# A change to a kernel

A Trainium2 kernel in raw Bass. Each change is traced through the code before it is run; then its result is given, and at the end why.

## The inputs

From the reference program:

~~~python
D_MODEL = 1024
BATCH = 1
SEQ = 1024
DEPTH = 1
DEC_BATCH = 8
DEC_SEQ = 4
PAST_LEN = 1024
PAGE_SIZE = 128
D_MIX = D_MODEL
D_A = D_MIX // 2
A_GROUPS = 8
A_GDIM = D_A // A_GROUPS
CHUNK = 128
D_B = D_MIX - D_A
NSA_HEADS = 8
HEAD_DIM = D_B // NSA_HEADS
NSA_KV_HEADS = 2
HPG = NSA_HEADS // NSA_KV_HEADS
KV_DIM = NSA_KV_HEADS * HEAD_DIM
CMP_LEN = 32
CMP_STRIDE = 16
CMP_HID = 2 * HEAD_DIM
SEL_BLOCK = 64
SEL_TOP = 16
WINDOW = 512
QBLOCK = 128
REL_BUCKETS = 32
REL_MAX_DIST = 128
MEM_LEN = 256
XA_HEADS = 4
XA_HEAD_DIM = D_MODEL // XA_HEADS
D_FF = 2816
CONV_W = 3
D_IN = 2 * D_A + D_B + 6 * KV_DIM + 3 * NSA_HEADS
NORM_EPS = 1e-6
NEG_INF = -1e30
FORCE_BONUS = 1e4
kernel_name = 'nsa_gmlp_hybrid_step'
~~~

The reference program's inputs, by name, type and shape:

~~~text
x_prompt: float32 [1, 1024, 1024]
x_sample: float32 [8, 4, 1024]
mem_prompt: float32 [1, 256, 1024]
cache_cmp_k: float32 [1, 80, 128, 2, 64]
cache_cmp_v: float32 [1, 80, 128, 2, 64]
cache_sel_k: float32 [1, 80, 128, 2, 64]
cache_sel_v: float32 [1, 80, 128, 2, 64]
cache_win_k: float32 [1, 8, 512, 2, 64]
cache_win_v: float32 [1, 8, 512, 2, 64]
cache_mem_k: float32 [1, 8, 256, 4, 256]
cache_mem_v: float32 [1, 8, 256, 4, 256]
state_conv: float32 [1, 8, 2, 2816]
page_table: int32 [8, 8]
g_mix: float32 [1, 1024]
w_in: float32 [1, 1024, 2328]
w_s: float32 [1, 8, 128, 128]
b_s: float32 [1, 8, 128]
ln_v_g: float32 [1, 512]
ln_v_b: float32 [1, 512]
w_cmp1_k: float32 [1, 32, 64, 128]
b_cmp1_k: float32 [1, 128]
w_cmp2_k: float32 [1, 128, 64]
b_cmp2_k: float32 [1, 64]
pe_cmp_k: float32 [1, 32, 64]
w_cmp1_v: float32 [1, 32, 64, 128]
b_cmp1_v: float32 [1, 128]
w_cmp2_v: float32 [1, 128, 64]
b_cmp2_v: float32 [1, 64]
pe_cmp_v: float32 [1, 32, 64]
rel_bias: float32 [32, 8]
g_a: float32 [1, 512]
g_b: float32 [1, 512]
w_o: float32 [1, 1024, 1024]
g_xa: float32 [1, 1024]
g_mem: float32 [1, 1024]
w_xq: float32 [1, 1024, 1024]
w_mk: float32 [1, 1024, 1024]
w_mv: float32 [1, 1024, 1024]
w_xo: float32 [1, 1024, 1024]
g_ffn: float32 [1, 1024]
w_up: float32 [1, 1024, 2816]
w_gate: float32 [1, 1024, 2816]
conv_w: float32 [1, 3, 2816]
conv_b: float32 [1, 2816]
w_down: float32 [1, 2816, 1024]
g_final: float32 [1024]
~~~

## The kernel

This version passes the check below. Parts that the changes do not touch are left out, as marked.

~~~python
import math
from contextlib import ExitStack
import numpy as np
import concourse.bass as bass
from concourse import mybir
F32 = mybir.dt.float32
F32R = mybir.dt.float32r
I32 = mybir.dt.int32
ALU = mybir.AluOpType
ACT = mybir.ActivationFunctionType
AX = mybir.AxisListType
P = 128
D = 1024
KD = D // P
SEQ = 1024
NS, TS = 8, 4
T = SEQ + NS * TS
TILES = SEQ // P + 1
SROWS = NS * TS
FREE3 = T // 3
DA = 512
AG, AGD = 8, 64
# ... lines 23 to 26 left out
NCMP = PAST // CS - 1
# ... lines 28 to 37 left out
TMW = 2 * DA + 2 * KV + 3 * H
VECS, VECW = 2048, 768
STRS, STRW = 1920, 640
O_HT = 0
O_W = O_HT + KD * T
BIG = O_W + KD * TMW + 64
O_M = 0
O_FM = O_M + TILES * D
O_VT = O_FM + 8 * T
O_TMP = O_VT + TILES * 2 * KV
O_CP = O_TMP + 2 * D
TOP = O_CP + 63 + 128 + 504 + 1024 + 1
def rows_of(t):
    return P if t < TILES - 1 else SROWS
class Chain:
    def __init__(self, eng, sem):
        self.eng, self.sem, self.n = eng, sem, 0
    def __call__(self, ins):
        self.n += 1
        ins.then_inc(self.sem, 1)
        self.eng.wait_ge(self.sem, self.n)
PIECES = [(0, FREE3), (FREE3, 2 * FREE3), (2 * FREE3, T)]
class FeatureNorm:
    def __init__(self, nc, K, tag, x, gain, pieces, sq, root, bank, adds=3, chunks=KD):
        S = K.sem
        self.chunks, self.halves = chunks, chunks // 4
        self.nc, self.K, self.x, self.gain, self.pieces, self.sq, self.r, self.bank, self.adds = \
            nc, K, x, gain, pieces, sq, root, bank, adds
        self.squared, self.summed, self.total, self.std = (S(f"{tag}_{n}") for n in ("squares", "sums", "total", "std"))
        self.rstd, self.scaled, self.linked = (S(f"{tag}_{n}") for n in ("rstd", "scaled", "dve"))
# ... lines 68 to 113 left out
def gather(sp, K, half, name, first=0, count=NS // 2):
# ... lines 115 to 124 left out
def gating_operands(K, I):
    tmp = K.top[:, O_TMP:O_TMP + 2 * D]
    cp = K.top[:, O_CP:TOP]
    ws = tmp[:, 2 * DA:].rearrange("p (g t) -> p g t", g=AG)
# ... lines 129 to 133 left out
def mixer_parts(nc):
    WR = TMW - 2 * DA
    with ExitStack() as mem:
        sb = lambda name, shape, side="left": mem.enter_context(nc.sbuf_tensor(name, shape, F32R, side=side))
# ... lines 138 to 140 left out
        sb("mix_pad_big", [P, BIG - 2 * KD * T], "right")
        low, high = sb("mix_x_low", [P, KD, T], "right"), sb("mix_x_high", [P, KD, T], "right")
        wr = sb("mix_w_rest", [P, 2, KD, WR])
        sb("mix_pad_u", [P, TILES * DA - 2 * KD * WR])
        late = sb("mix_w_late", [P, 2, 2, KD, P])
        sb("mix_pad_v", [P, TILES * DA - 4096])
        wv = sb("mix_w_v", [P, 2, KD, DA])
    return high, low, wv, wr, early, late
def output_parts(nc):
    with ExitStack() as mem:
        sb = lambda name, shape: mem.enter_context(nc.sbuf_tensor(name, shape, F32R))
        x3_high, x3_low = sb("out_x_high", [P, 4, T]), sb("out_x_low", [P, 4, T])
        sb("out_pad", [P, O_VT - 8 * T])
# ... lines 154 to 161 stand in the diff
    WR = TMW - 2 * DA
    CHUNKS = 4 + KD
    L = VECS + VECW
    high, low, wv, wr, early, late = K.mix_parts
    rstd = K.big[:, O_HT + 2 * KD * T:O_HT + 2 * KD * T + T]
    x, m, fm, vt = K.x_all, K.top[:, O_M:O_FM], K.top[:, O_FM:O_VT], K.top[:, O_VT:O_TMP]
    tmp, cp = K.top[:, O_TMP:O_TMP + 2 * D], K.top[:, O_CP:TOP]
    v_at = TILES * DA
    wv_landing = [a.rearrange("p (k n) -> p k n", k=2) for a in (tmp[:, 0:1024], tmp[:, 1024:2048], vt[:, 0:1024], vt[:, 1024:2048])]
# ... lines 171 to 173 left out
    lng, lnb = tmp[:, 0:DA], tmp[:, DA:2 * DA]
    ws = tmp[:, 2 * DA:].rearrange("p (g t) -> p g t", g=AG)
# ... lines 176 to 191 left out
    f_high, f_low, done, taken, u_made = S("fm_w_high"), S("fm_w_low"), S("fm_product"), S("fm_taken"), S("u_made")
    oh_came, product, rows, stored = S("bias_came"), S("bias_product"), S("bias_rows"), S("bias_dram")
    cuts = [(a, min(a + 512, L)) for a in range(0, L, 512)]
    def landing(i):
# ... lines 196 to 203 left out
    with nc.Block() as block:
        @block.sync
        def _(sp):
            def weights(i):
                if i in (2, 3, 4, 5) or i >= 8:
                    sp.wait_ge(f_low, i - 1)
                sp.dma_start(landing(i), I["w_fm"][i]).then_inc(f_came[i % 2 + (2 if i >= 6 else 0)], 16)
# ... lines 211 to 218 left out
            sp.dma_start(K.ident[:, :], I["ident"]).then_inc(small_came, 16)
# ... lines 220 to 238 left out
            sp.wait_ge(rest_taken, 2 * TILES)
            sp.dma_start(O["vt"].rearrange("t p n -> p t n"), K.VT[:, 0:8, :]).then_inc(K.out_sem, 16)
            sp.dma_start(O["vt_s"], K.VT[:SROWS, 8, :]).then_inc(K.out_sem, 16)
            sp.wait_ge(v_ready, 3)
            sp.dma_start(O["gmlp_v"], K.V[:SROWS, TILES - 1, :]).then_inc(K.out_sem, 16)
# ... lines 244 to 247 left out
            sp.wait_ge(done, 3)
            weights(6)
            weights(7)
            sp.wait_ge(done, 18)
# ... lines 252 to 260 left out
            for v in range(2):
                sp.dma_start(O["win_old"][v], I["win_old"][v][:, TS:WIN, :]).then_inc(K.out_sem, 16)
            sp.wait_ge(done, 3 * CHUNKS)
# ... lines 264 to 267 left out
        def _(pool):
# ... lines 269 to 271 left out
            for i in range(CHUNKS):
                pool.wait_ge(f_high, i + 1)
                nc.gpsimd.tensor_tensor(part(i, 1), landing(i), part(i, 0), ALU.subtract).then_inc(f_low, 1)
        @block.tensor
        def _(pe):
# ... lines 277 to 344 left out
            for i in range(CHUNKS):
                for p, (a, b) in enumerate(PIECES):
# ... lines 347 to 350 left out
                    elif p == 0:
                        pe.wait_ge(*((uv_taken, TILES) if i == 0 else (rest_taken, 2 * TILES)))
# ... lines 353 to 559 left out
    w2, pe_t, b1, b2k, b2v, _ = K.cmp_small
    for to, of in [(w2[v], I["w_cmp2"][v]) for v in range(2)] + [(pe_t[v], I["pe_cmp"][v]) for v in range(2)] + \
                  [(b1, I["b_cmp1"]), (b2k, I["b2k"]), (b2v, I["b2v"].to_broadcast([P, P]))]:
        sp.dma_start(to, of).then_inc(K.cmp_came, 16)
def compress_phase(nc, K, I, O):
    S = K.sem
# ... lines 566 to 573 left out
    first, hidden, second, out, biased = S("cmp_first"), S("cmp_hidden"), S("cmp_second"), S("cmp_out"), S("cmp_bias")
    pe_w1, summed, vch = S("cmp_pe_product"), S("cmp_pe_sums"), S("cmp_dve")
    terms = [ar[:, o:o + 2048].rearrange("p (q h) -> p q h", h=P) for o in (16384, 8192)]
# ... lines 577 to 581 left out
    with nc.Block() as block:
# ... lines 583 to 629 left out
        def _(act):
            for n, (v, half) in enumerate(rounds):
# ... lines 632 to 637 left out
                if half is None:
                    made = K.bank[2 * (n % 2)][:, 0:m]
                    to = hid[n % 2][:, 0:m]
                else:
                    made = hidden_columns(n).rearrange("p g (n c) -> p g n c", n=4)[:, :, :, 0:NCMP]
# ... lines 643 to 709 left out
    for to, of in [(K.big[:, O_HT + 12288:O_HT + 12288 + I["oh_s"].shape[1]], I["oh_s"]), (dq, I["dq"]), (gm, I["gmat"]),
                   (mn, I["mask_new"]), (mw, I["mask_win"]), (ovl[:NCMP], I["overlap"]), (jj, I["jidx"])] + \
                  [(t4[32 * q:32 * q + 32, :], I["rel_bias"]) for q in range(4)]:
        sp.dma_start(to, of).then_inc(K.sample_came, 16)
    for half in range(2):
# ... lines 715 to 717 left out
def sample_attention(nc, K, I):
    S = K.sem
# ... lines 720 to 725 left out
    qbd = ar[:, a + 512:a + 768].rearrange("p (n r) -> p n r", n=NS)
    OS = K.sample_o
    imp, eq = ar[:, a + 940:a + 957], ar[:, a + 960:a + 974]
    st = ar[:, a + 990:a + 1010]
# ... lines 730 to 737 left out
    o_turned, o_done = S("sa_o_turned"), S("sa_o_done")
# ... lines 739 to 926 left out
def prompt_attention(nc, K, I):
    S = K.sem
    ar = K.big[:, O_HT:BIG]
    first = K.first_strips
# ... lines 931 to 935 left out
    pt = [x.rearrange("p (b n) -> p b n", b=14) for x in (K.top[:, O_TMP:O_TMP + 1792], ar[:, 15488:17280])]
# ... lines 937 to 940 left out
    turned, copied, pv, o_taken = S("pa_turned"), S("pa_turned_taken"), S("pa_pv"), S("pa_o_taken")
# ... lines 942 to 1113 left out
def mix_output(nc, K, I, O, mkt, mv, qx):
    S = K.sem
    M, FM = K.top[:, O_M:O_FM], K.top[:, O_FM:O_VT]
    in_high, in_low = K.mix_parts[0], K.mix_parts[1]
    x3_high, x3_low, w_high, w_low = K.out_parts[:4]
    xg = K.memory
    landing = [FM[:, 6336 + D * u:6336 + D * (u + 1)] for u in range(2)]
# ... lines 1121 to 1137 left out
    w_came, w_split, w_made = [S(f"out_w{u}") for u in range(2)], S("out_w_high"), S("out_w_low")
# ... lines 1139 to 1142 left out
    BANKS = [(0, 1, 6), (7, 2, 3)]
# ... lines 1144 to 1154 left out
    with nc.Block() as block:
# ... lines 1156 to 1175 left out
        def _(act):
# ... lines 1177 to 1193 left out
            for s in range(STEPS + 2):
# ... lines 1195 to 1198 left out
                if s >= 2:
# ... lines 1200 to 1202 left out
                    nc.scalar.activation(in_high[:, k:k + 4, a:b], x[:, :, a:b], ACT.Copy).then_inc(ht_high, 1)
# ... lines 1204 to 1222 left out
            for p, (a, b) in enumerate(PIECES):
                act.wait_ge(total, p + 1)
                nc.scalar.activation(acc[:, a:b], K.bank[4 + p % 2][:, 0:b - a], ACT.Sqrt, bias=K.eps[:, 0:1], scale=1.0 / D).then_inc(std, 1)
# ... lines 1226 to 1228 left out
        def _(dve):
            def low_weights(n):
                dve.wait_ge(w_split, n + 1)
                if n == 1:
                    dve.wait_ge(mem_done, 15)
                nc.vector.tensor_tensor(w_low[:, n % 2], landing[n % 2], w_high[:, n % 2], ALU.subtract).then_inc(w_made, 1)
            def x_lows(c):
                h, l = x_part(c)
                dve.wait_ge(x_high, c + 1)
                nc.vector.scalar_tensor_tensor(l, K.XT[:, c, :], K.gains[:, 2, c:c + 1], h, ALU.mult, ALU.subtract).then_inc(x_low, 1)
# ... lines 1239 to 1244 left out
            for s in range(STEPS + 2):
# ... lines 1246 to 1250 left out
                if s >= 2:
# ... lines 1252 to 1254 left out
                    nc.vector.tensor_tensor(in_low[:, k:k + 4, a:b], x[:, :, a:b], in_high[:, k:k + 4, a:b], ALU.subtract).then_inc(ht_low, 1)
                for i in TAKES.get(s, ()):
                    dve.wait_ge(mem_inverted, 1)
                    dve.wait_ge(mem_done, i + 1)
                    nc.vector.tensor_tensor(mkt[:, i, :], K.bank[i % 6][:, 0:MEM], mem_r, ALU.mult).then_inc(mk_taken, 1)
# ... lines 1260 to 1264 left out
            for c in range(KD):
                for x, (a, b) in enumerate(PIECES):
                    dve.wait_ge(wo_done, 3 * c + x + 1)
                    nc.vector.tensor_tensor(K.XT[:, c, a:b], K.bank[BANKS[c % 2][x]][:, 0:b - a], K.XT[:, c, a:b], ALU.add).then_inc(added, 1)
# ... lines 1269 to 1283 left out
            for c in range(KD):
                for x, (a, b) in enumerate(PIECES):
                    dve.wait_ge(q_done, 3 * c + x + 1)
                    nc.vector.tensor_tensor(qx[:, c, a:b], K.bank[BANKS[c % 2][x]][:, 0:b - a], acc[:, a:b], ALU.mult).then_inc(q_taken, 1)
# ... lines 1288 to 1290 left out
        def _(pe):
# ... lines 1292 to 1302 left out
            def terms(n, k, x, high, low):
                a, b = PIECES[x]
                ws = slice(k * P, (k + 1) * P)
                for m, (wt, h) in enumerate(((w_high, high), (w_high, low), (w_low, high))):
                    last = nc.tensor.matmul(K.bank[BANKS[n % 2][x]][:, 0:b - a], wt[:, n % 2, ws], h[:, a:b],
                                            start=k + m == 0, stop=k == KD - 1 and m == 2)
                return last
# ... lines 1310 to 1363 left out
            for n in range(KD + 1, N):
                pe.wait_ge(w_made, n + 1)
                for x in range(3):
                    bank_free(n, x)
                    for k in range(KD):
                        last = terms(n, k, x, *x_part(k))
# ... lines 1370 to 1372 left out
class CrossSample:
    def __init__(self, K):
        S = K.sem
        top, big = K.top, K.big
        slot = lambda place, o: place[:, o:o + 2048]
        near = [slot(top, o) for o in (4160, 6208, O_FM + 4096, O_FM + 6144, O_FM + 8192, O_FM + 10240)]
        after = [slot(top, o) for o in (0, 2048, O_FM, O_FM + 2048)]
        keys = near[:3] + near[5:] + after[2:] + near[:2]
        values = near[3:5] + after[:2] + [near[2], near[5]] + after[:2]
# ... lines 1382 to 1388 stand in the diff
    def load_keys(self, sp, I, n):
# ... lines 1390 to 1396 stand in the diff
    pt = [w[:, 2048 + 1024 * b:2048 + 1024 * (b + 1)].rearrange("p (b n) -> p b n", b=8) for b in range(2)]
    st = [w[:, 4096 + 16 * b:4096 + 16 * (b + 1)] for b in range(2)]
    n = SEQ // P
    scores, neg, exps, probs = S("xp_scores"), S("xp_negmax"), S("xp_exp"), S("xp_probs")
    turned, taken, pv, o_taken, vch = S("xp_turned"), S("xp_turned_taken"), S("xp_pv"), S("xp_o_taken"), S("xp_dve")
    with nc.Block() as block:
        @block.sync
        def _(sp):
            for n in range(4):
# ... lines 1406 to 1411 stand in the diff
        @block.tensor
        def _(pe):
            def score(t):
                if t >= 2:
                    pe.wait_ge(exps, XH * (t - 1))
                for h in range(XH):
                    for k in range(2):
                        last = nc.tensor.matmul(K.bank[2 * (t % 2) + h // 2][:, (h % 2) * MEM:(h % 2 + 1) * MEM],
                                                qx[:, 2 * h + k, t * P:(t + 1) * P], mkt[:, 2 * h + k, :],
# ... lines 1421 to 1431 left out
            def out(t):
                for b in range(2):
                    pe.wait_ge(taken, 2 * t + b + 1)
                    if t:
                        pe.wait_ge(o_taken, 2 * (t - 1) + b + 1)
# ... lines 1437 to 1453 left out
        def _(dve):
# ... lines 1455 to 1471 left out
            dve.wait_ge(sample.zeroed, 1)
            for c in range(KD):
                nc.vector.tensor_copy(sample.qbd[:, c, :, 4 * (c // 2):4 * (c // 2) + 4],
                                      qx[:, c, SEQ:T].rearrange("p (n q) -> p n q", n=NS)).then_inc(sample.q_ready, 1)
# ... lines 1476 to 1487 left out
        def _(act):
            def exp(t):
# ... lines 1490 to 1493 left out
                for h in range(XH):
                    nc.scalar.activation(px[t % 2][:, h, :], K.bank[2 * (t % 2) + h // 2][:, (h % 2) * MEM:(h % 2 + 1) * MEM],
                                         ACT.Exp, bias=m[:, 4 + h:5 + h], scale=XHD ** -0.5,
                                         accum_out=m[:, 8 + h:9 + h]).then_inc(exps, 1)
            def out(t):
                for b in range(2):
                    act.wait_ge(pv, 2 * t + b + 1)
                    nc.scalar.activation(K.HT[:, 4 * b:4 * b + 4, t * P:(t + 1) * P],
                                         K.bank[6 + b][:, :].rearrange("p (c n) -> p c n", c=4), ACT.Copy).then_inc(o_taken, 1)
            exp(0)
            exp(1)
            for t in range(n):
                if t:
                    out(t - 1)
# ... lines 1508 to 1522 stand in the diff
            for n in range(2, 4):
                sample.load_values(sp, I, n)
            for n in range(4, 6):
                sample.load_keys(sp, I, n)
            for n in range(6, NS):
                sp.wait_ge(k_used, n - 5)
                sample.load_keys(sp, I, n)
            for n in range(4, 6):
                sp.wait_ge(k_used, n - 1)
                sample.load_values(sp, I, n)
# ... lines 1533 to 1542 stand in the diff
                    pe.wait_ge(exps, half)
                for c in range(KD):
                    for x in range(4):
                        n = 4 * half + x
                        if c == 0:
                            pe.wait_ge(k_came[n], 16)
                        last = nc.tensor.matmul(K.bank[0][32 * x:32 * x + 32, 0:MEM], qbd[:, c, n, :], kr[n][:, c, :],
                                                start=c == 0, stop=c == KD - 1)
                        if c == KD - 1:
                            last.then_inc(k_used, 1)
                pe.wait_ge(probs, half + 1)
                for m in range(2):
# ... lines 1555 to 1560 stand in the diff
                            n = 4 * half + x
                            if b + m == 0:
                                pe.wait_ge(v_came[n], 16)
                            last = nc.tensor.matmul(K.bank[2 + b][32 * x:32 * x + 32, :], pt[:, m, 32 * x:32 * x + 32],
# ... lines 1565 to 1581 stand in the diff
                nc.vector.tensor_scalar(st[:, 1:2], st[:, 0:1], -(XHD ** -0.5), None, ALU.mult).then_inc(neg, 1)
                dve.wait_ge(exps, half + 1)
                link(nc.vector.reciprocal(st[:, 3:4], st[:, 2:3]))
# ... lines 1585 to 1613 stand in the diff
    landing = sb("ff_weights", [P, 2, D])
    sq = sb("ff_squares", [P, KD, FREE3])
    w_high = sb("ff_weights_high", [P, 2, D], F32R)
    w_low = sb("ff_weights_low", [P, 2, D], F32R, side="right")
    a_high, a_low = sb("ff_act_high", [P, SLOTS, T], F32R, side="right"), sb("ff_act_low", [P, SLOTS, T], F32R, side="right")
    d_landing = sb("ff_down", [P, D], side="right")
    d_high, d_low = sb("ff_down_high", [P, 2, D], F32R, side="right"), sb("ff_down_low", [P, 2, D], F32R, side="right")
    ext, ct = sb("ff_row", [P, 1074], side="right")[:, :], sb("ff_conv", [P, T], side="right")[:, :]
    cpt = sb("ff_small", [P, 848], side="right")
    root = [K.x_tail[:, 256:608], K.x_tail[:, 608:960], sb("ff_root", [P, FREE3], side="right")[:, :]]
    prev = cpt[:, 0:FC * 16].rearrange("p (c n) -> p c n", c=FC)
    co = cpt[:, 352:352 + FC * 18].rearrange("p (c n) -> p c n", c=FC)
    cwb = cpt[:, 752:752 + FC * 4].rearrange("p (c n) -> p c n", c=FC)
# ... lines 1627 to 1640 stand in the diff
    act_made, act_split, act_low = S("ff_act"), S("ff_act_high_made"), S("ff_act_low_made")
    d_came, d_split, d_low_made = S("ff_down_came"), S("ff_down_high_made"), S("ff_down_low_made")
    down_done, down_taken = S("ff_down_product"), S("ff_down_taken")
    norm = FeatureNorm(nc, K, "fin", K.XT, K.gains[:, 5, :], ENDS, [sq], root[:2], K.bank[5])
# ... lines 1645 to 1650 stand in the diff
    def down_place(c):
        if c >= FC - 2:
            return w_high[:, c % 2, :], w_low[:, c % 2, :]
        return d_high[:, c % 2, :], d_low[:, c % 2, :]
    parts = [(p, c, c + (4 if p < E else 2)) for p in range(E + 1) for c in range(0, KD, 4 if p < E else 2)]
    with nc.Block() as block:
        @block.sync
        def _(sp):
            for n in range(2, KD):
                sp.wait_ge(low_done[n % 2], n // 2)
                sp.dma_start(landing[:, n % 2], I["w_xo"][n]).then_inc(came[n % 2], 16)
# ... lines 1662 to 1668 stand in the diff
            for c in range(1, FC + 1):
                for x, name in enumerate(("w_up", "w_gate")):
                    if c < FC:
                        sp.wait_ge(low_done[x], XB + c)
                        sp.dma_start(landing[:, x], I[name][c]).then_inc(came[x], 16)
# ... lines 1674 to 1679 left out
            sp.dma_start(O["conv"], co).then_inc(K.out_sem, 16)
            for n, (p, c, e) in enumerate(parts):
                a, b = ENDS[p]
                sp.wait_ge(norm.scaled, n + 1)
                sp.dma_start(O["y"][:, c:e, a:b], K.XT[:, c:e, a:b]).then_inc(K.out_sem, 16)
            sp.wait_ge(K.out_sem, 16 * K.outs(1 + len(parts)))
        @block.gpsimd
        def _(pool):
            def weights(s, c):
                pool.wait_ge(w_split[s], XB + c + 1)
                nc.gpsimd.tensor_tensor(w_low[:, s], landing[:, s], w_high[:, s], ALU.subtract).then_inc(low_done[s], 1)
            def down(c):
                pool.wait_ge(d_split, c + 1)
                h, l = down_place(c)
                nc.gpsimd.tensor_tensor(l, d_landing[:, :], h, ALU.subtract).then_inc(d_low_made, 1)
            def activation(c):
                pool.wait_ge(act_split, c + 1)
                nc.gpsimd.tensor_tensor(a_low[:, c % SLOTS], ct, a_high[:, c % SLOTS], ALU.subtract).then_inc(act_low, 1)
# ... lines 1698 to 1710 left out
        def _(pe):
            def products(c, s, x):
                a, b = PIECES[x]
                for k in range(KD):
                    ws = slice(k * P, (k + 1) * P)
# ... lines 1716 to 1719 left out
            def up_and_gate(c):
                for s, (done, taken) in enumerate(((up_done, up_taken), (gate_done, act_made))):
                    pe.wait_ge(low_done[s], XB + c + 1)
# ... lines 1723 to 1725 left out
                    last.then_inc(done, 1)
# ... lines 1727 to 1735 left out
            def down(g):
                pe.wait_ge(act_low, 2 * g + 2)
                pe.wait_ge(d_low_made, 2 * g + 2)
                for p in range(3):
                    for o in range(KD):
# ... lines 1741 to 1743 left out
                        down_part(K.bank[6 + n % 2], PIECES[p], o, (2 * g, 2 * g + 1), True, True).then_inc(down_done, 1)
            def last_down():
# ... lines 1746 to 1765 left out
                pe.wait_ge(end_sum, 2)
                a, b = ENDS[E]
                for n, c in enumerate((0, 4, 5, 6, 7)):
                    if c:
                        pe.wait_ge(end_sq, c + 1)
                    last = nc.tensor.matmul(K.bank[5][:, 0:b - a], K.ones[:, :], sq[:, c, 0:b - a], start=n == 0, stop=n == 4)
                last.then_inc(norm.total, 1)
            def terms(bank, slot, x, k, high, low):
                a, b = PIECES[x]
                ws = slice(k * P, (k + 1) * P)
                for m, (wt, h) in enumerate(((w_high, high), (w_high, low), (w_low, high))):
                    last = nc.tensor.matmul(K.bank[bank][:, 0:b - a], wt[:, slot, ws], h[:, k, a:b],
                                            start=k + m == 0, stop=k == KD - 1 and m == 2)
                return last
            def spread(p, bank):
                a, b = PIECES[p]
# ... lines 1782 to 1790 stand in the diff
                        last = terms(BANKS[n % 2][x], n % 2, x, k, xo_high, xo_low)
                    last.then_inc(xo_done, 1)
            pe.wait_ge(low_done[0], XB + 1)
            pe.wait_ge(added, 3 * (KD - 1))
            for k in range(KD):
                pe.wait_ge(low_made, k + 1)
                for x in range(3):
                    last = terms(x, 0, x, k, high, low)
            last.then_inc(up_done, 1)
            pe.wait_ge(added, PRODUCTS)
# ... lines 1801 to 1803 left out
            pe.wait_ge(low_done[1], XB + 1)
# ... lines 1805 to 1819 left out
        def _(act):
            def weights(s, c):
                act.wait_ge(came[s], 16 * (XB + c) + 16)
                nc.scalar.activation(w_high[:, s], landing[:, s], ACT.Copy).then_inc(w_split[s], 1)
            def down(c):
                act.wait_ge(d_came, 16 * c + 16)
# ... lines 1826 to 1837 stand in the diff
                    weights(c % 2, 0)
                act.wait_ge(added, 3 * (c + 1))
                if c > 1:
                    act.wait_ge(summed, c - 1)
                nc.scalar.activation(x_sq if c else acc, K.XT[:, c, :], ACT.Square).then_inc(squared, 1)
                nc.scalar.activation(high[:, c, :], K.XT[:, c, :], ACT.Copy, scale=K.gains[:, 4, c:c + 1]).then_inc(high_made, 1)
            for p, (a, b) in enumerate(PIECES):
                act.wait_ge(total, p + 1)
                nc.scalar.activation(root[p][:, 0:b - a], K.bank[(6, 7, 6)[p]][:, 0:b - a], ACT.Sqrt, bias=K.eps[:, 0:1],
                                     scale=1.0 / D).then_inc(std, 1)
            for c in range(FC):
# ... lines 1849 to 1867 left out
                nc.scalar.activation(a_high[:, c % SLOTS], ct, ACT.Copy).then_inc(act_split, 1)
# ... lines 1869 to 1880 left out
        def _(dve):
            count = [0]
            def link(ins):
                count[0] += 1
                ins.then_inc(vch, 1)
# ... lines 1886 to 1892 stand in the diff
                                               ALU.mult, ALU.subtract).then_inc(low_made, 1)
            def conv(c):
                wt = [cwb[:, c, x:x + 1] for x in range(4)]
                nc.vector.tensor_copy(es[:, :, 0:2], prev[:, c, :].rearrange("p (n q) -> p n q", q=2))
                dve.wait_ge(up_done, c + 1)
                n = SEQ - 2 * FREE3
                nc.vector.tensor_tensor(ext[:, 2:2 + FREE3], K.bank[0][:, 0:FREE3], root[0], ALU.mult)
                nc.vector.tensor_tensor(ext[:, 2 + FREE3:2 + 2 * FREE3], K.bank[1][:, 0:FREE3], root[1], ALU.mult)
                nc.vector.tensor_tensor(ext[:, 2 + 2 * FREE3:2 + SEQ], K.bank[2][:, 0:n], root[2][:, 0:n], ALU.mult)
                nc.vector.tensor_tensor(es[:, :, 2:6], K.bank[2][:, n:FREE3].rearrange("p (n q) -> p n q", n=NS),
                                        root[2][:, n:FREE3].rearrange("p (n q) -> p n q", n=NS), ALU.mult).then_inc(up_taken, 1)
# ... lines 1904 to 1913 left out
                nc.vector.scalar_tensor_tensor(cs, es[:, :, 2:6], wt[2], cs, ALU.mult, ALU.add).then_inc(conv_done, 1)
            def gate(c):
# ... lines 1916 to 1920 left out
                for x, (a, b) in enumerate(PIECES):
                    last = nc.vector.tensor_tensor(ct[:, a:b], ct[:, a:b], K.bank[3 + x][:, 0:b - a], ALU.mult)
                last.then_inc(act_made, 1)
            def add(g):
                for p, (a, b) in enumerate(PIECES):
                    for o in range(KD):
                        n = g * TILE + p * KD + o
                        dve.wait_ge(down_done, n + 1)
                        if g and n % TILE == 0:
# ... lines 1930 to 1942 stand in the diff
                if c:
                    dve.wait_ge(squared, c + 1)
                    if c > 1:
# ... lines 1946 to 1948 left out
            for p, (a, b) in enumerate(PIECES):
# ... lines 1950 to 1997 left out
def program(nc, I, O):
    ctx = ExitStack()
    with ctx:
        K = Places()
        K.n_out, K.page_regs = 0, None
        first_part, K.sems = ExitStack(), []
        def phase_sem(name):
            K.sems.append(first_part.enter_context(nc.semaphore(name)))
            return K.sems[-1]
        K.sem = phase_sem
        sb = lambda name, shape, dt=F32: ctx.enter_context(nc.sbuf_tensor(name, shape, dt))
        K.ident = sb("ident", [P, P])
        K.ones = sb("ones", [P, P])
        K.gains = sb("gains", [P, 6, KD])
        K.GT = sb("gates_by_token", [P, TILES, 3 * H])
        K.GS = sb("gates_by_head", [P, H, TILES - 1, 3])
        K.stat = sb("stat", [P, 3, 3 * TILES])
        K.eps = sb("eps", [P, 1])
        K.rtok = K.stat[:, 0, 2 * TILES:3 * TILES]
        K.table = sb("table", [BUCKETS + 1, H])
        K.page_table = sb("pages", [1, NS * NPAGE], I32)
        K.n_pool = I["pool_sel"].shape[0]
        x_place, big_place, top_place = ExitStack(), ExitStack(), ExitStack()
        K.mix_parts = mixer_parts(nc)
        K.out_parts = output_parts(nc)
        x = x_place.enter_context(nc.sbuf_tensor("x", [P, TILES * D], F32, side="right"))
        K.big = big_place.enter_context(nc.sbuf_tensor("big", [P, BIG], F32, side="right"))
        K.top = top_place.enter_context(nc.sbuf_tensor("top", [P, TOP], F32))
        K.ps = ctx.enter_context(nc.psum_tensor("ps", [P, 8 * 512], F32))
        K.bank = [K.ps[:, 512 * b:512 * (b + 1)] for b in range(8)]
        K.XT = x[:, 0:KD * T].rearrange("p (c n) -> p c n", c=KD)
        K.HT = K.big[:, O_HT:O_W].rearrange("p (k n) -> p k n", k=KD)
        K.x_all = x
        K.U = K.top[:, O_M:O_M + 4 * T].rearrange("p (c n) -> p c n", c=4)
        K.V = K.top[:, O_M + TILES * DA:O_FM].rearrange("p (t n) -> p t n", t=TILES)
        K.BT = K.top[:, O_M + TILES * DA:O_M + TILES * DA + 4 * T].rearrange("p (c n) -> p c n", c=4)
        K.FM = K.top[:, O_FM:O_VT].rearrange("p (c n) -> p c n", c=8)
        K.VT = K.top[:, O_VT:O_TMP].rearrange("p (t n) -> p t n", t=TILES)
        cp = K.top[:, O_CP:TOP]
        K.KCP, K.VCP = cp[:, 0:63], cp[:, 64:192]
        K.KCS = cp[:, 192:696].rearrange("p (n c) -> p n c", n=NS)
        K.VCS = cp[:, 696:1720].rearrange("p (n c) -> p n c", n=NS)
        K.vec_dram = nc.dram_tensor("bias_rows", [H, VECS + VECW], F32).ap()
        K.gates_dram = nc.dram_tensor("sample_gates", [SROWS, 3 * H], F32).ap()
        K.out_sem, K.gates_sem, K.wtm_sem, K.gating_sem, K.x_came = (
            ctx.enter_context(nc.semaphore(name)) for name in
            ("outputs_written", "gates_in_dram", "token_major_weights", "gating_operands", "x_came_again"))
        K.slots = [x[:, 0:8192], K.big[:, O_HT:O_HT + 8192]]
        K.slots_came = [K.sem(f"pages_half{i}") for i in range(2)]
# ... lines 2047 to 2049 left out
        K.sample_small = (e[:, 0:128], e[:, 128:256], e[:, 256:384].rearrange("p (h n) -> p h n", h=2), e[:, 384:401],
                          e[:, 402:406], e[:, 408:416], e[:, 416:422].rearrange("p (h b) -> p h b", h=2), e[:, 424:438])
        K.cmp_small = ([c[:, 64 * v:64 * (v + 1)] for v in range(2)], [c[:, 128 + 16 * v:144 + 16 * v] for v in range(2)],
                       c[:, 160:162], c[:, 162:163], c[:, 192:320], c[:, 164:166])
        K.cmp_came = K.sem("compress_operands")
        K.cmp_w1 = [a.rearrange("p (q h) -> p q h", h=P) for a in (t, K.big[:, O_HT + 10240:O_HT + 12288])]
        K.cmp_w1_came = [K.sem(f"cmp_w{v}_came") for v in range(2)]
        K.sample_came = K.sem("sample_operands")
        K.sample_o = K.big[:, BIG - 256:BIG].rearrange("p (h n) -> p h n", h=2)
        K.memory = K.top[:, O_FM + 4 * T:O_FM + 4 * T + KD * MEM].rearrange("p (c n) -> p c n", c=KD)
        K.memory_std = x[:, KD * T:KD * T + MEM]
        K.mem_first, K.mem_first_came = K.big[:, BIG - D:BIG], ctx.enter_context(nc.semaphore("mem_first_came"))
        K.first_strips = ([x[:, STRS * g:STRS * (g + 1)] for g in range(2)],
                          [x[:, 2 * STRS + STRW * g:2 * STRS + STRW * (g + 1)] for g in range(2)], K.sem("pa_strip0"))
        K.pools = {"cmp": I["pool_cmp"], "sel": I["pool_sel"]}
        K.windows = [(K.V[:, 0:4, :], K.V[:, 4:8, :]),
                     tuple(K.big[:, O_HT + 8192 + 2048 * i:O_HT + 10240 + 2048 * i].rearrange("p (n t) -> p n t", n=4) for i in range(2))]
        K.windows_came = [K.sem(f"windows{i}") for i in range(2)]
# ... lines 2068 to 2093 left out
        first_part.close()
        mkt = K.top[:, O_FM:O_FM + 2048].rearrange("p (k n) -> p k n", k=KD)
        mv = K.top[:, O_FM + 2048:O_FM + 4096].rearrange("p (t n) -> p t n", t=2)
# ... lines 2097 to 2110 stand in the diff
    exact = BUCKETS // 2
    large = exact + (np.log(np.maximum(n, 1) / exact) / math.log(MAXDIST / exact) * (BUCKETS - exact)).astype(np.int64)
    return np.where(n < exact, n, np.minimum(large, BUCKETS - 1))
def constants():
    c = {"ident": np.eye(P)}
# ... lines 2116 to 2133 left out
    for half in range(2):
# ... lines 2135 to 2150 left out
def kernel(**inputs):
# ... lines 2152 to 2204 left out
    arrays, I, O = {}, {}, {}
# ... lines 2206 to 2208 left out
        I[n] = nc.dram_tensor(f"in_{n}", a.shape, mybir.dt.from_np(a.dtype), kind="ExternalInput").ap()
    for n, s in shapes.items():
        O[n] = nc.dram_tensor(f"out_{n}", s, F32, kind="ExternalOutput").ap()
# ... lines 2212 to 2231 left out
~~~

## The check

Each version is built for the chip and then run in the instruction-level simulator with its race detector on. The run must end, and the outputs must be finite and agree with the reference within bounds. A version can fail by a data race, a semaphore race, a deadlock, NaN or inf, wrong values, a read of memory that it has not written, or a refusal by the build. The simulator fills memory that was never written with NaN and refuses most reads of bytes that still belong to an earlier tile.

## Change 1, to the kernel above

~~~diff
--- before.py
+++ after.py
@@ -154,8 +154,11 @@
         w_high, w_low = sb("out_w_high", [P, 2, D]), sb("out_w_low", [P, 2, D])
     with ExitStack() as mem:
         mem.enter_context(nc.sbuf_tensor("first_pad", [P, 2 * KD * T], F32))
-        first = mem.enter_context(nc.sbuf_tensor("first_xo", [P, 2, D], F32))
-    return x3_high, x3_low, w_high, w_low, first
+        mem.enter_context(nc.sbuf_tensor("first_pad2", [P, 2 * D + KD * FREE3], F32))
+        first_high = mem.enter_context(nc.sbuf_tensor("first_xo_high", [P, 2, D], F32R))
+        mem.enter_context(nc.sbuf_tensor("first_pad_x", [P, TILES * D], F32, side="right"))
+        first_low = mem.enter_context(nc.sbuf_tensor("first_xo_low", [P, 2, D], F32R, side="right"))
+    return x3_high, x3_low, w_high, w_low, first_high, first_low
 def mixer_inputs(nc, K, I, O):
     S = K.sem
     GROUPS = [(0, 384), (384, 768), (768, T)]
@@ -1382,7 +1385,9 @@
         self.kr = [x.rearrange("p (c m) -> p c m", c=KD) for x in keys]
         self.vr = [x.rearrange("p (m n) -> p m n", m=2) for x in values]
         self.qbd = slot(top, O_FM + 12288).rearrange("p (c n r) -> p c n r", c=KD, n=NS)
-        self.tmp = big[:, O_HT + 2 * KD * T:O_HT + 2 * KD * T + 1544]
+        self.tmp = K.x_all[:, KD * T:KD * T + 520]
+        last = self.kr[4].rearrange("p c m -> p (c m)")[:, 0:D]
+        self.ox = [self.qbd[:, :, 0:4, :].rearrange("p c n r -> p c (n r)"), last.rearrange("p (c n) -> p c n", c=KD)]
         assert O_FM + 12288 + 2048 <= TOP
         self.k_came, self.v_came = ([S(f"xs_{x}{n}") for n in range(NS)] for x in "kv")
         self.zeroed, self.q_ready = S("xs_zeroed"), S("xs_q")
@@ -1390,7 +1395,7 @@
         sp.dma_start(self.kr[n], I["mem_kt"][n]).then_inc(self.k_came[n], 16)
     def load_values(self, sp, I, n):
         sp.dma_start(self.vr[n], I["mem_v"][n].rearrange("(m p) n -> p m n", p=P)).then_inc(self.v_came[n], 16)
-def cross_prompt(nc, K, I, qx, mkt, mv, sample):
+def cross_prompt(nc, K, I, qx, mkt, mv, sample, first):
     S = K.sem
     w = K.top[:, O_M:O_M + 4160]
     px = [w[:, 1024 * b:1024 * (b + 1)].rearrange("p (h m) -> p h m", h=XH) for b in range(2)]
@@ -1406,6 +1411,8 @@
                 sample.load_keys(sp, I, n)
             for n in range(2):
                 sample.load_values(sp, I, n)
+            for c in range(2):
+                sp.dma_start(first.landing[:, c], I["w_xo"][c]).then_inc(first.came[c], 16)
         @block.gpsimd
         def _(pool):
             nc.gpsimd.memset(sample.qbd, 0.0).then_inc(sample.zeroed, 1)
@@ -1508,15 +1515,22 @@
                 if t + 2 < n:
                     exp(t + 2)
             out(n - 1)
-def cross_sample(nc, K, I, sample, landing, w_came):
+class FirstOutput:
+    def __init__(self, K):
+        self.landing = K.big[:, BIG - 2 * D:BIG].rearrange("p (c n) -> p c n", c=2)
+        self.high, self.low = K.out_parts[4:]
+        self.came, self.split, self.made = ([K.sem(f"ff_{x}_{y}") for x in ("up", "gate")] for y in ("came", "high", "low"))
+        self.done = K.sem("xo_first")
+def cross_sample(nc, K, I, sample, first):
     S = K.sem
     kr, vr, qbd, tmp, k_came, v_came = sample.kr, sample.vr, sample.qbd, sample.tmp, sample.k_came, sample.v_came
-    px, pt, ox, st = tmp[:, 0:256], tmp[:, 256:512].rearrange("p (m r) -> p m r", m=2), tmp[:, 512:1536], tmp[:, 1536:1544]
+    px, pt, st, ox = tmp[:, 0:256], tmp[:, 256:512].rearrange("p (m r) -> p m r", m=2), tmp[:, 512:520], sample.ox
     k_used = S("xs_keys_used")
     neg, exps, probs, turned, taken = S("xs_negmax"), S("xs_exp"), S("xs_probs"), S("xs_turned"), S("xs_turned_taken")
     pv, o_taken, o_turned, vch = S("xs_pv"), S("xs_o_taken"), S("xs_o_turned"), S("xs_dve")
     low, high = K.mix_parts[0], K.mix_parts[1]
-    parted = S("xs_prompt_high")
+    parted, prompt_low = S("xs_prompt_high"), S("xs_prompt_low")
+    inserted, sample_high, s_vch = S("xs_inserted"), S("xs_sample_high"), S("xs_sample_low")
     with nc.Block() as block:
         @block.sync
         def _(sp):
@@ -1533,10 +1547,20 @@
             for n in range(6, NS):
                 sp.wait_ge(pv, n - 3)
                 sample.load_values(sp, I, n)
-            for c in range(2):
-                sp.dma_start(landing[c], I["w_xo"][c]).then_inc(w_came[c], 16)
         @block.tensor
         def _(pe):
+            def first_output(c, k0, k1):
+                pe.wait_ge(first.made[c], 1)
+                for k in range(k0, k1):
+                    pe.wait_ge(prompt_low, k + 1)
+                    ws = slice(k * P, (k + 1) * P)
+                    for x in range(2):
+                        a, b = PIECES[x]
+                        for m, (wt, h) in enumerate(((first.high, high), (first.high, low), (first.low, high))):
+                            last = nc.tensor.matmul(K.bank[6 * c + x][:, 0:b - a], wt[:, c, ws], h[:, k, a:b],
+                                                    start=k + m == 0, stop=k == KD - 1 and m == 2)
+                        if k == KD - 1:
+                            last.then_inc(first.done, 1)
             pe.wait_ge(sample.q_ready, KD)
             for half in range(2):
                 if half:
@@ -1555,6 +1579,8 @@
                     last = nc.tensor.transpose(K.bank[1][:, m * P:(m + 1) * P], px[:, m * P:(m + 1) * P], K.ident[:, :])
                 last.then_inc(turned, 1)
                 pe.wait_ge(taken, half + 1)
+                if half:
+                    first_output(0, 0, 4)
                 for b in range(2):
                     for m in range(2):
                         for x in range(4):
@@ -1565,17 +1591,23 @@
                                                     vr[n][:, m, b * 512:(b + 1) * 512], start=m == 0, stop=m == 1)
                             if b + m == 2:
                                 last.then_inc(pv, 1)
+                if half:
+                    first_output(0, 4, KD)
                 pe.wait_ge(o_taken, half + 1)
                 for c in range(KD):
-                    last = nc.tensor.transpose(K.bank[4 + c // 4][:, (c % 4) * P:(c % 4 + 1) * P], ox[:, c * P:(c + 1) * P], K.ident[:, :])
+                    last = nc.tensor.transpose(K.bank[4 + c // 4][:, (c % 4) * P:(c % 4 + 1) * P], ox[half][:, c], K.ident[:, :])
                 last.then_inc(o_turned, 1)
+            first_output(1, 0, KD)
         @block.vector
         def _(dve):
             link = Chain(dve, vch)
+            def first_weights(c):
+                dve.wait_ge(first.split[c], 1)
+                nc.vector.tensor_tensor(first.low[:, c], first.landing[:, c], first.high[:, c], ALU.subtract).then_inc(first.made[c], 1)
             def lows(first, last):
                 for c in range(first, last):
                     dve.wait_ge(parted, c + 1)
-                    nc.vector.tensor_tensor(low[:, c, 0:SEQ], K.HT[:, c, 0:SEQ], high[:, c, 0:SEQ], ALU.subtract)
+                    nc.vector.tensor_tensor(low[:, c, 0:SEQ], K.HT[:, c, 0:SEQ], high[:, c, 0:SEQ], ALU.subtract).then_inc(prompt_low, 1)
             for half in range(2):
                 dve.wait_ge(k_used, 4 * half + 4)
                 link(nc.vector.tensor_reduce(st[:, 0:1], K.bank[0][:, 0:MEM], AX.X, ALU.max))
@@ -1585,29 +1617,47 @@
                 nc.vector.tensor_scalar(px, px, st[:, 3:4], None, ALU.mult).then_inc(probs, 1)
                 dve.wait_ge(turned, half + 1)
                 nc.vector.tensor_copy(pt, K.bank[1][:, 0:2 * P].rearrange("p (m r) -> p m r", m=2)).then_inc(taken, 1)
-                lows(4 * half, 4 * half + 3)
+                if half:
+                    first_weights(0)
+                lows(4 * half, 4 * half + 3 + half)
                 dve.wait_ge(pv, 4 * half + 4)
-                nc.vector.tensor_copy(ox, K.ps[:, 1024:2048]).then_inc(o_taken, 1)
-                lows(4 * half + 3, 4 * half + 4)
+                nc.vector.tensor_copy(ox[half], K.ps[:, 1024:2048].rearrange("p (c n) -> p c n", c=KD)).then_inc(o_taken, 1)
+                if half:
+                    first_weights(1)
+                else:
+                    lows(3, 4)
                 dve.wait_ge(o_turned, half + 1)
                 for c in range(KD):
                     src = K.bank[4 + c // 4][:, (c % 4) * P:(c % 4 + 1) * P].rearrange("p (n r) -> p n r", n=4)[:, :, 4 * (c // 2):4 * (c // 2) + 4]
                     last = nc.vector.tensor_copy(K.HT[:, c, SEQ + 16 * half:SEQ + 16 * half + 16].rearrange("p (n q) -> p n q", n=4), src)
-                link(last)
+                last.then_inc(inserted, 1)
+            dve.wait_ge(sample_high, 1)
+            nc.vector.tensor_tensor(low[:, :, SEQ:T], K.HT[:, :, SEQ:T], high[:, :, SEQ:T], ALU.subtract).then_inc(s_vch, 1)
+            dve.wait_ge(s_vch, 1)
         @block.scalar
         def _(act):
+            def first_weights(c):
+                act.wait_ge(first.came[c], 16)
+                nc.scalar.activation(first.high[:, c], first.landing[:, c], ACT.Copy).then_inc(first.split[c], 1)
             for half in range(2):
                 act.wait_ge(neg, half + 1)
                 if half:
                     act.wait_ge(turned, half)
                 nc.scalar.activation(px, K.bank[0][:, 0:MEM], ACT.Exp, bias=st[:, 1:2], scale=XHD ** -0.5,
                                      accum_out=st[:, 2:3]).then_inc(exps, 1)
+                if half:
+                    act.wait_ge(k_used, NS)
+                    act.wait_ge(o_turned, 1)
+                    first_weights(0)
                 for c in range(4 * half, 4 * half + 4):
                     nc.scalar.activation(high[:, c, 0:SEQ], K.HT[:, c, 0:SEQ], ACT.Copy).then_inc(parted, 1)
+            first_weights(1)
+            act.wait_ge(inserted, 2)
+            nc.scalar.activation(high[:, :, SEQ:T], K.HT[:, :, SEQ:T], ACT.Copy).then_inc(sample_high, 1)
 SLOTS = 4
 PAIRS = FC // 2
 ENDS = [(x, x + T // 4) for x in range(0, T, T // 4)]
-def cross_output_and_ffn(nc, K, I, O, came, mem):
+def cross_output_and_ffn(nc, K, I, O, first, mem):
     S = K.sem
     sb = lambda name, shape, dt=F32, **side: mem.enter_context(nc.sbuf_tensor(name, shape, dt, **side))
     high, low = sb("ff_in_high", [P, KD, T], F32R), sb("ff_in_low", [P, KD, T], F32R)
@@ -1627,14 +1677,13 @@
     es = ext[:, 1026:1074].rearrange("p (n q) -> p n q", n=NS)
     cs = ct[:, SEQ:T].rearrange("p (n q) -> p n q", n=NS)
     xo_done, added, high_made, low_made = S("xo_product"), S("xo_added"), S("xo_high"), S("xo_low")
-    xo_high, xo_low, first_xo = K.mix_parts[1], K.mix_parts[0], K.out_parts[4]
+    xo_high, xo_low, came = K.mix_parts[1], K.mix_parts[0], first.came
     flat = sq.rearrange("p c n -> p (c n)")
     acc, x_sq = flat[:, 0:T], flat[:, T:2 * T]
-    sample_high, sample_low = S("xo_sample_high"), S("xo_sample_low")
     squared, summed, total, std, inverted = S("ffn_squares"), S("ffn_sums"), S("ffn_total"), S("ffn_std"), S("ffn_inverted")
     XB = KD // 2
-    BANKS = [(0, 1, 2), (5, 6, 7)]
-    w_split, low_done = ([S(f"ff_{s}_{x}") for s in ("up", "gate")] for x in ("high", "low"))
+    BANKS = [(0, 1, 2), (6, 7, 5)]
+    w_split, low_done = first.split, first.made
     small, zeroed = S("ff_small_came"), S("ff_zeroed")
     up_done, gate_done, up_taken = S("ff_up"), S("ff_gate"), S("ff_up_taken")
     conv_done, gelu_done, vch = S("ff_conv_done"), S("ff_gelu"), S("ff_dve")
@@ -1645,6 +1694,8 @@
     end_sq, end_sum = S("fin_end_squares"), S("fin_end_sums")
     E = len(ENDS) - 1
     PRODUCTS = 3 * KD
+    def xo_products(c):
+        return c + 1 if c < 2 else 3 * c - 1
     TILE = 3 * KD
     LAST = (PAIRS - 2) * TILE
     EARLY = 4
@@ -1662,7 +1713,7 @@
             for x, name in enumerate(("w_up", "w_gate")):
                 sp.wait_ge(low_done[x], XB)
                 sp.dma_start(landing[:, x], I[name][0]).then_inc(came[x], 16)
-            sp.wait_ge(xo_done, PRODUCTS)
+            sp.wait_ge(xo_done, xo_products(KD - 1))
             sp.dma_start(prev, I["conv_prev"]).then_inc(small, 16)
             sp.dma_start(cwb, I["conv_wb"]).then_inc(small, 16)
             sp.dma_start(d_landing[:, :], I["w_down"][0]).then_inc(d_came, 16)
@@ -1782,9 +1833,7 @@
                 nc.tensor.matmul(K.bank[bank][:, 0:b - a], K.ones[:, :], acc[:, a:b], start=True, stop=True).then_inc(total, 1)
             for n in range(KD):
                 pe.wait_ge(low_done[n % 2], n // 2 + 1)
-                for x in range(3):
-                    if n == 0 and x == 2:
-                        pe.wait_ge(sample_low, 1)
+                for x in range(2 if n < 2 else 0, 3):
                     if n >= 2:
                         pe.wait_ge(added, 3 * (n - 2) + x + 1)
                     for k in range(KD):
@@ -1826,12 +1875,9 @@
                 nc.scalar.activation(down_place(c)[0], d_landing[:, :], ACT.Copy).then_inc(d_split, 1)
             def xo_weights(n):
                 act.wait_ge(came[n % 2], 16 * (n // 2 + 1))
-                nc.scalar.activation(w_high[:, n % 2], (first_xo if n < 2 else landing)[:, n % 2], ACT.Copy).then_inc(w_split[n % 2], 1)
-            xo_weights(0)
-            nc.scalar.activation(xo_high[:, :, SEQ:T], K.HT[:, :, SEQ:T], ACT.Copy).then_inc(sample_high, 1)
-            xo_weights(1)
+                nc.scalar.activation(w_high[:, n % 2], landing[:, n % 2], ACT.Copy).then_inc(w_split[n % 2], 1)
             for c in range(KD):
-                act.wait_ge(xo_done, 3 * (c + 1))
+                act.wait_ge(xo_done, xo_products(c))
                 if c + 2 < KD:
                     xo_weights(c + 2)
                 else:
@@ -1886,7 +1932,7 @@
                 dve.wait_ge(vch, count[0])
             def xo_weights(n):
                 dve.wait_ge(w_split[n % 2], n // 2 + 1)
-                nc.vector.tensor_tensor(w_low[:, n % 2], (first_xo if n < 2 else landing)[:, n % 2], w_high[:, n % 2], ALU.subtract).then_inc(low_done[n % 2], 1)
+                nc.vector.tensor_tensor(w_low[:, n % 2], landing[:, n % 2], w_high[:, n % 2], ALU.subtract).then_inc(low_done[n % 2], 1)
             def low_part(c):
                 dve.wait_ge(high_made, c + 1)
                 nc.vector.scalar_tensor_tensor(low[:, c, :], K.XT[:, c, :], K.gains[:, 4, c:c + 1], high[:, c, :],
@@ -1930,13 +1976,12 @@
                             dve.wait_ge(down_taken, n)
                         nc.vector.tensor_tensor(K.XT[:, o, a:b], K.bank[6 + n % 2][:, 0:b - a], K.XT[:, o, a:b],
                                                 ALU.add).then_inc(down_taken, 1)
-            xo_weights(0)
-            dve.wait_ge(sample_high, 1)
-            nc.vector.tensor_tensor(xo_low[:, :, SEQ:T], K.HT[:, :, SEQ:T], xo_high[:, :, SEQ:T], ALU.subtract).then_inc(sample_low, 1)
-            xo_weights(1)
             for c in range(KD):
                 for x, (a, b) in enumerate(PIECES):
-                    dve.wait_ge(xo_done, 3 * c + x + 1)
+                    if c < 2 and x < 2:
+                        dve.wait_ge(first.done, 2 * c + x + 1)
+                    else:
+                        dve.wait_ge(xo_done, xo_products(c) + x - 2)
                     nc.vector.tensor_tensor(K.XT[:, c, a:b], K.bank[BANKS[c % 2][x]][:, 0:b - a], K.XT[:, c, a:b], ALU.add).then_inc(added, 1)
                 if c + 2 < KD:
                     xo_weights(c + 2)
@@ -2097,14 +2142,13 @@
         qx = K.big[:, O_W:O_W + KD * T].rearrange("p (c n) -> p c n", c=KD)
         mix_output(nc, K, I, O, mkt, mv, qx)
         sample = CrossSample(K)
-        landing = [K.out_parts[4][:, c] for c in range(2)]
-        w_came = [K.sem(f"ff_{x}_came") for x in ("up", "gate")]
-        cross_prompt(nc, K, I, qx, mkt, mv, sample)
-        cross_sample(nc, K, I, sample, landing, w_came)
+        first = FirstOutput(K)
+        cross_prompt(nc, K, I, qx, mkt, mv, sample, first)
+        cross_sample(nc, K, I, sample, first)
         top_place.close()
         big_place.close()
         with ExitStack() as mem:
-            cross_output_and_ffn(nc, K, I, O, w_came, mem)
+            cross_output_and_ffn(nc, K, I, O, first, mem)
         x_place.close()
 def bucket(dist):
     n = np.maximum(dist, 0)
~~~

### Trace

1. Hunks in order.
   - `output_parts`: `first_xo` gives way to `first_high` (left) and `first_low` (right), both F32R.
   - `CrossSample`: `tmp` moves to the tail of x; `ox` becomes two places, in `qbd` and in `kr[4]`.
   - `cross_prompt`: loads two `w_xo` chunks into `first.landing`.
   - `FirstOutput`: landing, high, low, and `came/split/made/done`.
   - `cross_sample`: output products 0 and 1 for pieces 0 and 1, in banks 0, 1 and 6, 7; the sample columns are split here.
   - `cross_output_and_ffn`: reuses those semaphores, changes `BANKS`, and counts `xo_done` through `xo_products`; prologue splits are removed.
   - `program`: wiring.

2. Addresses, in floats. T=1056 and KD*T=8448. TMW=1024+256+24=1304, so BIG=8448+10432+64=18944. O_FM=9216, O_VT=17664, O_TMP=19968, O_CP=22016, TOP=23736. `first_high` starts at 16896+2048+2816=21760 and ends at 23808. The feed-forward tiles `high, low, landing, sq, w_high` put `w_high` at 16896+2048+2816=21760 as well, so the two are the same bytes. On the right, both `first_low` and `w_low` follow 9216 floats of x, which is big[16896:18944]. `first.landing` is big[BIG-2048:BIG], the same range again.

3. Is `low = landing - high` over its own input a fault? Each output element sits on its own input element, and `tensor_tensor` has no 2-port mode by the Trainium skill's VectorE page, so the split-halves overlap hazard does not arise. ACT reads landing before `split`, and DVE writes after `dve.wait_ge(first.split[c], 1)`. Closed.

4. Does the landing load in `cross_prompt` hit live data? `qx` is big[8448:16896] and HT is big[0:8448], so the load starts exactly behind qx. The old `tmp` began at 16896 too, but has moved. `mem_first` lies in this range; its name belongs to the memory work of the phase before, and the parts of `mix_output` that use it are left out. No printed line of `cross_prompt` touches the range.

5. `tmp` is x[8448:8968]; XT ends at 8448 and x is 9216 wide, so it fits. `px, pt, st` take 256+256+8=520. The feed-forward `root` uses `x_tail` only in the next block.

6. `first_high` at 21760 overlaps `qbd` (21504..23552). ACT writes it after `act.wait_ge(k_used, NS)`, when all eight score groups have read qbd, and after `act.wait_ge(o_turned, 1)`, when ox[0] has been transposed. `near[5]` ends at 21504, below 21760. Closed by those two waits.

7. ox[0] is `qbd[:, :, 0:4, :]`, 128 columns at stride 256. DVE writes it in half 0 after k_used 4 and pv 4; half 1 scores read only n=4..7. ox[1] is the first 1024 of kr[4]=after[2], top[9216:10240]. It is written after k_used 8. The value places are near3, near4, after0, after1, near2, near5, after0, after1; none is after2, and kr[6], kr[7] are near0, near1. `ox[half][:, c]` is [128,128], and the ps view is [128,8,128], so shapes match.

8. Banks. Scores use 0, transposes 1, values 2 and 3, turned outputs 4 and 5. `first_output(0,0,4)` writes 0 and 1 after `pe.wait_ge(taken, half + 1)` with value 2. Taken 2 follows turned 2, probs 2, exps 2 and the linked max, so the ACT and DVE reads of banks 0 and 1 are finished. The value products between the two calls touch only 2 and 3, so the open sums in 0 and 1 keep their bits. Banks 6 and 7 were last read in the preceding block. Each has one start at k+m=0 and one stop at k=7, m=2.

9. Operands. `prompt_low` reaches 3 and 4 in half 0, then `lows(4, 8)` gives 5..8. PE waits k+1; DVE had waited `parted` k+1, so high is covered too. Pieces 0 and 1 read columns 0..703, all below SEQ; the insertions write 1024 and up. `low` is HT's place, `high` is qx's, by the swapped unpacking of `mix_parts`; qx is dead by then.

10. Could this deadlock? In half 1 PE waits made[0]; DVE issues that after taken 2, waiting for split[0]; ACT needs k_used 8, o_turned 1 and came[0]=16, all earlier. `first_output(0,4,KD)` needs prompt_low 8, which DVE reaches before its pv 8 wait. PE then needs o_taken 2, after pv 8, already issued. made[1] needs split[1], which ACT issues without DVE. PE asks for it only after o_turned 2. No cycle.

11. The removed `link(last)`: half 1 transposes overwrite banks 4 and 5 after o_taken 2, which DVE issues behind the half 0 insertions. The skill's PSUM page says the VectorE queue is strict FIFO, and the sum of waits between them (neg, exps, turned, pv) is long. `inserted` has one incrementer, and 2 follows the sixteen copies. ACT then copies columns SEQ:T, DVE waits sample_high and writes the low ones, and `dve.wait_ge(s_vch, 1)` closes them.

12. Counts next. `first.done` reaches 1,2 for c=0 and 3,4 for c=1; DVE waits 2c+x+1. `xo_done` gets 1 at (0,2), 2 at (1,2), then 3 per chunk. `xo_products(0)=1`, `(1)=2`, `(2)=5`, `(7)=20`, and the total is 2+18=20. DVE waits `xo_products(c)+x-2`: c=0 gives 1, c=2 gives 3,4,5, c=7 gives 18,19,20. `came` for n=2 is 16*2=32, `split` and `made` start at 1, as before for n<2. The new ff landing is fresh space, so `low_done >= 1` for n=2 already holding is harmless.

13. Is w_high slot 0 overwritten early? `xo_weights(2)` waits xo_done 1, product (0,2), behind the first_output matmuls on PE; matmuls complete in program order by the skill's TensorE page. Slot 1 waits for 2 likewise. Banks: n=0 uses 0,1,2, n=1 uses 6,7,5, n=2 waits added 1 for bank 0, n=3 waits added 4 for bank 6. The later `terms(x, 0, ...)` in banks 0..2 waits added 21, through c=6. The totals in 6, 7, 6 come behind `added, PRODUCTS`, and added still reaches 24.

14. A wait on xo_done for 24 would hang, since it ends at 20. The printed ones use 20. The pool's lines there are left out and not guessed at. About three more semaphores are live; a total cannot be formed. `first_high` passes TOP by 72 floats, the same end as the existing w_high.

15. Weighing: no fault follows from the printed lines. The riskiest new access is the ACT write of `first.high` over qbd and ox[0], closed by `act.wait_ge(k_used, NS)` and `act.wait_ge(o_turned, 1)`. The remaining doubt lies in left-out waits on the shortened count. The forecast is a pass.

Verdict before the run: it passes the check (chance of passing: 84 in 100).

### Result

The version read memory that it had not written, or went out of bounds.

~~~text
RuntimeError: Attempt to read data for sbuf tensor ff_weights_high (id: 43) accessed memory that's potentially conflicting with
  - first_xo_high (line 158, 
~~~

## Trying a fix

The message, cut after `line 158,`, says that a read through `ff_weights_high` met bytes belonging to `first_xo_high`. Both tensors start at float 21760, as step 2 counts, but equal addresses do not make one tensor the owner of the other's data. `cross_sample` writes chunks 0 and 1 only through `first.high` and `first.low`. Change 1 removed `xo_weights(0)` and `xo_weights(1)`, which had filled `w_high` and `w_low`. The remaining products, n=0 and n=1 with x=2, still call `terms`, which reads those feed-forward handles before anything is written through them. `w_low` over `first_xo_low` is the same slip. These two products must read through the handles that were written; later chunks are written through `w_high` and `w_low`. Choosing the pair at the call keeps the early splits; splitting again would undo them.

~~~diff
--- before.py
+++ after.py
@@ -1822,8 +1822,8 @@
                     last = nc.tensor.matmul(K.bank[5][:, 0:b - a], K.ones[:, :], sq[:, c, 0:b - a], start=n == 0, stop=n == 4)
                 last.then_inc(norm.total, 1)
-            def terms(bank, slot, x, k, high, low):
+            def terms(bank, slot, x, k, high, low, weights=(w_high, w_low)):
                 a, b = PIECES[x]
                 ws = slice(k * P, (k + 1) * P)
-                for m, (wt, h) in enumerate(((w_high, high), (w_high, low), (w_low, high))):
+                for m, (wt, h) in enumerate(((weights[0], high), (weights[0], low), (weights[1], high))):
                     last = nc.tensor.matmul(K.bank[bank][:, 0:b - a], wt[:, slot, ws], h[:, k, a:b],
                                             start=k + m == 0, stop=k == KD - 1 and m == 2)
@@ -1838,5 +1838,6 @@
                         pe.wait_ge(added, 3 * (n - 2) + x + 1)
                     for k in range(KD):
-                        last = terms(BANKS[n % 2][x], n % 2, x, k, xo_high, xo_low)
+                        last = terms(BANKS[n % 2][x], n % 2, x, k, xo_high, xo_low,
+                                     K.out_parts[4:] if n < 2 else (w_high, w_low))
                     last.then_inc(xo_done, 1)
             pe.wait_ge(low_done[0], XB + 1)
~~~

Products 0 and 1 now read both weight halves through the tensors that ACT and DVE wrote. The first write through `w_high` to slot 0 waits for `xo_done` 1, and slot 1 waits for 2, so the aliased bytes are not replaced early. No count, bank or allocation changes. Chunks from n=2 keep the old handles. The remaining risk is a second fault later in the feed-forward block, likely in a left-out wait or read; the printed counts agree. Chance of passing: 86 in 100.

The patched version passed the check.

The run confirms that both products of piece 2 read acceptably once they name the tensors that were written; it was not run on a chip. The patch only quiets the check: bytes, instructions and waits are as before, and no part of the change is given up. "splitting again would undo them" is too strong: it would repeat the splits, while pieces 0 and 1 stayed early. No run tested the high and low halves apart.

## Why change 1 failed

The rule that decides the case is part of the check as stated: most reads of bytes that still belong to an earlier tile are refused, whatever the addresses say. Before the change, ACT and DVE filled `w_high` and `w_low` for n < 2 in the same block, from `first_xo`, and `terms` read them under those names.

On a chip, by the printed arithmetic (16896 + 2048 + 2816 on the left, 9216 floats behind x on the right), the matmul would read the intended weights either way. Only the checker objects; not run on a chip.

The trace in hindsight. Step 2 says "the two are the same bytes"; that is true, but it does not settle under which tensor's name they may be read. Steps 12 and 13 then ran n = 0 and n = 1, and step 12 noted that `split` and `made` "start at 1, as before for n<2". Neither asked who had written `w_high` under that name, though the deleted `xo_weights(0)` and `xo_weights(1)` stood in the diff beside the remaining `xo_weights(c + 2)`. Step 15's "no fault follows from the printed lines" was therefore false, and it placed the remaining doubt in the left-out lines.

Step 11 leaned on the sum of waits being long, which orders nothing. What orders it is the part step 11 also named: DVE issues the half 1 `o_taken` copy behind the half 0 insertions in one queue, and the Trainium skill's PSUM page gives VectorE a strict FIFO queue. The recount of `xo_products` (1, 2, 5, 20) and of the banks holds.

To carry over. When a change moves the writing of a buffer into an earlier allocation placed at the same address, list every remaining read under the later tensor's name and find its writer under that name; equal addresses do not satisfy this checker.
